# A change to a kernel

A Trainium2 kernel in raw Bass. Each change is traced through the code before it is run; then its result is given, and at the end why.

## The inputs

From the reference program:

~~~python
D_MODEL = 1024
BATCH = 1
SEQ = 256
DEPTH = 2
EPS = 1e-6
ROPE_THETA = 10000.0
N_BRANCH = 3
LRU_WIDTH = 512
LRU_BLOCKS = 8
LRU_BLOCK = LRU_WIDTH // LRU_BLOCKS
LRU_CONV = 4
LRU_C = 8.0
RET_HEADS = 8
RET_DK = 64
RET_DV = 64
RET_CHUNK = 128
MLA_HEADS = 8
MLA_Q_RANK = 384
MLA_KV_RANK = 256
MLA_NOPE = 64
MLA_ROPE = 32
MLA_V = 64
ATTN_BLOCK = 128
D_FF = 2816
FFN_CONV = 3
IN_SIZES = (LRU_WIDTH, LRU_WIDTH,
            RET_HEADS * RET_DK, RET_HEADS * RET_DK, RET_HEADS * RET_DV, RET_HEADS * RET_DV,
            MLA_Q_RANK, MLA_KV_RANK, MLA_ROPE,
            N_BRANCH * D_MODEL)
N_IN = (2 * LRU_WIDTH + 2 * RET_HEADS * RET_DK + 2 * RET_HEADS * RET_DV
        + MLA_Q_RANK + MLA_KV_RANK + MLA_ROPE + N_BRANCH * D_MODEL)
kernel_name = "hybrid_lru_retention_mla_convglu"
~~~

The reference program's inputs, by name, type and shape:

~~~text
x: float32 [1, 256, 1024]
c: float32 [1, 1024]
positions: int32 [1, 256]
ada_w: float32 [2, 1024, 6144]
ada_b: float32 [2, 6144]
mix_pre_g: float32 [2, 1024]
mix_post_g: float32 [2, 1024]
w_in: float32 [2, 1024, 6816]
lru_conv_w: float32 [2, 4, 512]
lru_conv_b: float32 [2, 512]
lru_wa: float32 [2, 8, 64, 64]
lru_ba: float32 [2, 512]
lru_wx: float32 [2, 8, 64, 64]
lru_bx: float32 [2, 512]
lru_lambda: float32 [2, 512]
lru_wo: float32 [2, 512, 1024]
ret_wo: float32 [2, 512, 1024]
mla_q_norm_g: float32 [2, 384]
mla_w_uq: float32 [2, 384, 768]
mla_kv_norm_g: float32 [2, 256]
mla_w_ukv: float32 [2, 256, 1024]
mla_wo: float32 [2, 512, 1024]
w_out: float32 [2, 1024, 1024]
ffn_pre_g: float32 [2, 1024]
ffn_post_g: float32 [2, 1024]
ffn_w_up: float32 [2, 1024, 5632]
ffn_conv_w: float32 [2, 3, 5632]
ffn_conv_b: float32 [2, 5632]
ffn_w_down: float32 [2, 2816, 1024]
~~~

## The kernel

This version passes the check below. Parts that the changes do not touch are left out, as marked.

~~~python
from contextlib import ExitStack
import numpy as np
import concourse.bass as bass
from concourse import mybir
P = 128
F32 = mybir.dt.float32
F32R = mybir.dt.float32r
I32 = mybir.dt.int32
ACT = mybir.ActivationFunctionType
ALU = mybir.AluOpType
AX_X = mybir.AxisListType.X
EPS = 1e-6
ROPE_THETA = 10000.0
LRU_C = 8.0
RING = 3
# ... lines 16 to 21 left out
    def at(self, l, k):
        return l * self.n + k
def constants(seq):
# ... lines 25 to 31 left out
        half = dim // 2
# ... lines 33 to 44 left out
    diag = np.where(np.arange(P)[None, :] <= np.arange(P)[:, None], 0.0, -1e30)
# ... lines 46 to 48 left out
    eps = np.full((P, 1), EPS)
# ... lines 50 to 62 left out
def vectors(inputs):
    L = inputs["ada_b"].shape[0]
# ... lines 65 to 70 left out
def trunk_kernel(nc, A, consts, out):
    L, N_ADA, D = A["ada_rows"].shape
    T = A["x"].shape[1]
    DK = D // P
    TC = T // P
    FF = A["ffn_w_down"].shape[1]
    NFF = FF // P
# ... lines 78 to 81 left out
    QK, KVK = QR // P, KVR // P
# ... lines 83 to 95 left out
    J = {}
    def block(name, src, k, cols):
        J[name] = len(mixer_blocks)
# ... lines 99 to 124 left out
    NM = len(mixer_blocks)
    PAIRS = NFF // 2
    NB = NM + 3 * PAIRS
# ... lines 128 to 136 left out
        before = [b for b in range(j) if SLOT[b] == SLOT[j]]
        return before[-1] if before else max(b for b in range(NB) if SLOT[b] == SLOT[j]) - NB
    ctx = ExitStack()
    with ctx:
        def sb(name, shape, dt=F32):
            return ctx.enter_context(nc.sbuf_tensor(name, shape, dt))
        def sem(name):
            return ctx.enter_context(nc.semaphore(name))
        def sig(name, per_layer):
            return Sig(sem(name), per_layer)
        PS = ctx.enter_context(nc.psum_tensor("banks", [P, 8, 512], F32))
        raw = sb("raw", [P, RING, 2048])
# ... lines 149 to 151 left out
        h32 = sb("h32", [P, DK, T])
        h_hi = sb("h_hi", [P, DK, T], F32R)
        h_lo = sb("h_lo", [P, DK, T], F32R)
        adw = sb("adw", [P, 2, D])
        cbc = sb("cbc", [P, D])
        mraw = sb("mraw", [P, 3 * DK])
# ... lines 158 to 162 left out
        mod = sb("mod", [P, 24])
        hscale = sb("hscale", [P, DK])
        gcol = sb("gcol", [P, DK])
        st = sb("st", [P, 16])
        sums, part = sb("sums", [P, 2, TC, 2]), sb("part", [P, 2, TC])
        diag = sb("diag", [P, TC, P])
# ... lines 169 to 173 left out
        AB = sb("AB", [P, 8, T])
        CD = sb("CD", [P, 8, T])
        EF = sb("EF", [P, 8, T])
# ... lines 177 to 187 left out
        pos_i = kr[:].bitcast(I32)
# ... lines 189 to 192 left out
        inv_ret, inv_mla, eps, q_eps, tiny = (piece(2 * P + i, 1) for i in range(5))
# ... lines 194 to 197 left out
        col = {**COL, "-8sp": P + 120, "8sp": P + 124}
        def PC(l, name, i=0, n=1):
            return par[:, l, col[name] + i:col[name] + i + n]
# ... lines 201 to 203 left out
        blk_used = sig("blk_used", NB)
        NT = 3 * DK
        ADA0 = 2 * DK
        c_in, cst_in, pos_in, x_in, vec_in = (sem(n) for n in ("c_in", "cst_in", "pos_in", "x_in", "vec_in"))
# ... lines 208 to 213 stand in the diff
        sp_a, sp_d = sem("sp_act"), sem("sp_dve")
        adw_in = [sem(f"adw_in{i}") for i in range(2)]
        ada_red = sig("ada_red", 2 * NT)
        tick, sp_tick = sem("pool_tick"), sem("sp_tick")
        mod_evac, mod_ready = sig("mod_evac", 2), sig("mod_ready", 2)
# ... lines 219 to 225 stand in the diff
        wbd_in = sig("wbd_in", 64)
        v_ps, v_ev = sig("v_ps", 1), sig("v_ev", 2)
        g_th, g_ev = sig("g_th", 2), sig("g_ev", 2)
# ... lines 229 to 255 left out
        f_gl, f_t, f_hi, f_lo = (sig(n, PAIRS) for n in ("f_gl", "f_t", "f_hi", "f_lo"))
        out_done = sem("out_done")
        def ada0_buf(t):
            def half(b, i):
                return b[:, 4 * i:4 * i + 4, :].rearrange("p a b -> p (a b)")
# ... lines 261 to 266 stand in the diff
            eng.wait_ge(blk_used.s, blk_used.at(l, RING + j + 1))
        def gate_bank(m):
            return 4 if m == 0 else (6, 5)[m % 2]
        def block_shape(t, j):
            _, k, cols = mixer_blocks[j]
            return t[:, SLOT[j], 0:k * cols].rearrange("p (k n) -> p k n", k=k)
# ... lines 273 to 291 left out
        def rope_rows(h):
            r = (64 if h % 2 == 0 else 0) + 32 * (h % 4 // 2)
            return slice(r, r + 32)
        def ffn_shape(t, slot, kind):
            k = 2 if kind == "down" else DK
            return t[:, slot, :].rearrange("p (k n) -> p k n", k=k)
        blk = ctx.enter_context(nc.Block())
# ... lines 299 to 319 stand in the diff
                        continue
                    sp.wait_ge(lo_ready.s, lo_ready.at(l, RING + previous(j) + 1))
                    if l == 0 and j in (1, 2):
                        sp.wait_ge(ada0_red, (6, 9)[j - 1])
                    sp.sem_inc(sp_tick, 1)
                    sp.dma_start(block_shape(raw, j), src(l)).then_inc(slot_in(j).s, 16)
                    if j == 4:
                        sp.wait_ge(wbd_zero, 1)
                        for m, name in enumerate(("lru_wa", "lru_wx")):
                            for b in range(2):
                                blockw = A[name][bass.ds(l, 1)].rearrange("a (i b) h k -> (a b) h i k", b=2)[b]
                                sp.dma_start(wbd[64 * b:64 * b + 64, m, :, 64 * b:64 * b + 64], blockw).then_inc(wbd_in.s, 16)
                def up(l, c0, n):
                    return A["ffn_w_up"][bass.ds(l, 1)].rearrange("a (k p) n -> p (a k) n", p=P)[:, :, bass.ds(c0, n)]
                def load(j_wait, slot, kind, src):
                    sp.wait_ge(lo_ready.s, lo_ready.at(l, j_wait))
                    sp.sem_inc(sp_tick, 1)
                    sp.dma_start(ffn_shape(raw, slot, kind), src).then_inc(raw_in[slot].s, 16)
# ... lines 338 to 347 left out
            for n in range(2 * TC):
                c, cols = n // 2, slice(512 * (n % 2), 512 * (n % 2) + 512)
                sp.wait_ge(x_ready.s, x_ready.at(L, n + 1))
                sp.dma_start(out_v[:, c, cols], x[:, c, cols]).then_inc(out_done, 16)
            sp.wait_ge(out_done, 32 * TC)
# ... lines 353 to 371 left out
        def _(act):
# ... lines 373 to 377 left out
            def sines(first):
                act.wait_ge(ang_ready, 1 + first // 2)
                for t in (sinr, cosr, sinm, cosm)[first:first + 2]:
                    A_(t[:], t[:], ACT.Sin).then_inc(trig_ready, 1)
            def softplus_exp():
                act.wait_ge(sp_d, 2)
                A_(spt[:, 2], spt[:, 1], ACT.Exp, scale=-1.0).then_inc(sp_a, 1)
# ... lines 385 to 387 left out
            def split_hi(l, j, dst, src):
                act.wait_ge(slot_in(j).s, slot_in(j).at(l, 16 * (NTH[j] + 1)))
                act.wait_ge(blk_used.s, blk_used.at(l, RING + previous(j) + 1))
                A_(dst, src, ACT.Copy).then_inc(hi_ready.s, 1)
            def split_block(l, j):
                if j == J[("c", 2)]:
                    r = block_shape(raw, j)
                    d = w_hi[:, SLOT[j], :].rearrange("p (k n) -> p k n", k=DK)
                    act.wait_ge(slot_in(j).s, slot_in(j).at(l, 16 * (NTH[j] + 1)))
                    act.wait_ge(blk_used.s, blk_used.at(l, RING + previous(j) + 1))
                    A_(d[:, :, 0:P], r[:, :, 0:P], ACT.Copy)
                    A_(d[:, :, P:2 * P].rearrange("p k (q n) -> p k q n", q=4),
                       r[:, :, P:P + 32].unsqueeze(2).to_broadcast([P, DK, 4, 32]), ACT.Copy).then_inc(hi_ready.s, 1)
                elif j == J[("ukv", 0)]:
                    act.wait_ge(slot_in(j).s, slot_in(j).at(l, 16 * (NTH[j] + 1)))
                    act.wait_ge(blk_used.s, blk_used.at(l, RING + previous(j) + 1))
                    for d, r in zip(kv_parts(w_hi, j, True), kv_parts(raw, j, False)):
                        a = A_(d, r, ACT.Copy)
                    a.then_inc(hi_ready.s, 1)
                elif j in (J[("uq", 0)], J[("uq", 1)]):
                    act.wait_ge(slot_in(j).s, slot_in(j).at(l, 16 * (NTH[j] + 1)))
                    act.wait_ge(blk_used.s, blk_used.at(l, RING + previous(j) + 1))
                    for d, r in zip(uq_parts(w_hi, j, True), uq_parts(raw, j, False)):
                        a = A_(d, r, ACT.Copy)
                    a.then_inc(hi_ready.s, 1)
                elif j < NM:
# ... lines 414 to 443 stand in the diff
                    product_done(act, l, NM - 1 if ph == 0 else NB - 1)
                else:
                    act.wait_ge(y_ps.s, y_ps.at(l, 3 * ph + 2 * c + half + 1))
                junk = (CD, AB)[c][:].rearrange("p a b -> p (a b)")[:, 512 * half:512 * half + 512]
                A_(junk, PS[:, 2 * c + half, :], ACT.Square, accum_out=sums[:, 1, c, half:half + 1]).then_inc(p_ss.s, 1)
                act.wait_ge(p_ss.s, p_ss.at(l, 2 * n + half + 1))
                if half == 0:
                    A_(part[:, 1, c:c + 1], sums[:, 1, c, 0:1], ACT.Identity, scale=1.0 / D, bias=eps).then_inc(p_pt.s, 1)
                else:
                    act.wait_ge(p_pt.s, p_pt.at(l, n + 1))
                    A_(st[:, 8 + c:9 + c], sums[:, 1, c, 1:2], ACT.Sqrt, scale=1.0 / D,
                       bias=part[:, 1, c:c + 1]).then_inc(p_sq.s, 1)
            def half_end(l, ph, first):
                post_square(l, ph, 0, 0)
                post_square(l, ph, 0, 1)
                if l == L - 1 and ph == 1:
# ... lines 460 to 494 stand in the diff
                product_done(act, l, J[("v", 1)])
                A_(flat2(CD, 1), PS[:, 3, :], ACT.Copy).then_inc(v_ev.s, 1)
                for j in range(4, 9):
                    split_block(l, j)
                    if l == 0 and j in (4, 8):
                        sines((0, 2)[j // 8])
                for i in range(2):
                    product_done(act, l, J[("lx", i)])
                    for t in (2 * i, 2 * i + 1):
                        a = A_(EF[:, t, :], PS[:, (3, 1)[i], T * (t % 2):T * (t % 2) + T], ACT.Identity,
                               scale=PC(l, "lru_conv_w", 12 + t), bias=PC(l, "lru_conv_b", t))
# ... lines 506 to 509 left out
                def lru_gates(i):
                    for n in (2 * i, 2 * i + 1):
                        act.wait_ge(lr_ps.s, lr_ps.at(l, n + 1))
                        for b in range(2):
                            t = 2 * (n % 2) + b
                            a = A_(h32[:, (4 if i == 0 else 0) + t, :], PS[:, (5, 0, 3, 1)[n], T * b:T * b + T], ACT.Sigmoid,
                                   bias=PC(l, "lru_ba" if i == 0 else "lru_bx", t))
# ... lines 517 to 524 left out
                A_(flat2(tmp, 0), PS[:, 4, :], ACT.Square).then_inc(c_sq.s, 1)
# ... lines 526 to 617 left out
                def softmax_exp(p):
                    act.wait_ge(s_neg.s, s_neg.at(l, p + 1))
                    for b in range(2):
                        for c, cols in enumerate((slice(0, P), slice(P, 3 * P))):
                            a = A_(pbuf[:, b, cols], pbuf[:, b, cols], ACT.Exp, scale=lat_rc[:, c:c + 1],
                                   bias=sneg[:, c, b:b + 1], accum_out=ssum[:, c, 2 * p + b:2 * p + b + 1])
# ... lines 624 to 634 left out
                def lru_high():
                    act.wait_ge(l_o.s, l_o.at(l, 1))
                    A_(ob_hi[:, 0:4, :], EF[:, 4:8, :], ACT.Copy).then_inc(l_ohi.s, 1)
                def merged_hi(i):
# ... lines 639 to 643 left out
                    A_(flat2(ob_hi if i < 2 else oa_hi, i % 2), flat2(h32, i), ACT.Copy, scale=0.5).then_inc(m_hi.s, 1)
                for m in range(12):
# ... lines 646 to 655 left out
                    if m % 2 == 1:
                        split_block(l, j + RING + 2)
# ... lines 658 to 664 left out
                merged_hi(2)
                merged_hi(3)
                split_block(l, NM - 1)
                act.wait_ge(st_zero, 1)
# ... lines 669 to 675 stand in the diff
                        act.wait_ge(f_t.s, f_t.at(l, i))
                    for b in range(2):
                        a = A_(EF[:, 2 * part + b, :], PS[:, 4 + part, T * b:T * b + T], ACT.Identity,
                               scale=par[:, l, bass.ds(i * 2 + col["tap2"] + NFF * (1 - part) + b, 1)],
                               bias=par[:, l, bass.ds(i * 2 + col["ffn_conv_b"] + NFF * (1 - part) + b, 1)])
                    a.then_inc(up_c0.s, 1)
                def gelu(i):
                    act.wait_ge(up_c.s, up_c.at(l, i * 2 + 1))
                    A_(flat2(EF, 0), flat2(EF, 0), ACT.Gelu_apprx_tanh).then_inc(f_gl.s, 1)
                def hidden_hi(i, half=0):
                    act.wait_ge(f_t.s, f_t.at(l, i + 1))
                    A_(flat2(oa_hi, half), flat2(tmp, 0), ACT.Copy).then_inc(f_hi.s, 1)
                def ffn_split(i, part):
                    slot = SLOT[NM + 2 + part]
                    j = i * 3 + (NM + 2 + part)
                    act.wait_ge(raw_in[slot].s, raw_in[slot].at(l, i * 16 + 16 * (NTH[NM + 2 + part] + 1)))
                    act.wait_ge(blk_used.s, blk_used.at(l, j + 1))
                    A_(w_hi[:, slot, :], raw[:, slot, :], ACT.Copy).then_inc(hi_ready.s, 1)
# ... lines 694 to 721 left out
        def _(dve):
# ... lines 723 to 745 left out
            def softplus(stage):
# ... lines 747 to 752 left out
                elif stage == 1:
                    dve.wait_ge(sp_a, 1)
                    V.tensor_scalar(spt[:, 3], spt[:, 2], 1.0, None, ALU.add).then_inc(sp_d, 1)
                    dve.wait_ge(sp_d, 3)
                    step(V.tensor_scalar(spt[:, 6], spt[:, 3], 1.0, None, ALU.subtract))
                    step(V.tensor_tensor(spt[:, 6], spt[:, 2], spt[:, 6], ALU.subtract))
                    step(V.reciprocal(spt[:, 7], spt[:, 3]))
                    step(V.tensor_tensor(spt[:, 6], spt[:, 6], spt[:, 7], ALU.mult))
                    step(V.scalar_tensor_tensor(spt[:, 6], spt[:, 5], 0.0, spt[:, 6], ALU.max, ALU.add))
                else:
                    dve.wait_ge(sp_a, 2)
                    step(V.tensor_tensor(spt[:, 6], spt[:, 6], spt[:, 4], ALU.add))
                    for l0 in range(L):
                        for name, sign in (("-8sp", -LRU_C), ("8sp", LRU_C)):
                            ins = V.tensor_scalar(par[:, l0, col[name]:col[name] + WK], spt[:, 6, WK * l0:WK * l0 + WK], sign,
                                                  None, ALU.mult)
# ... lines 769 to 777 stand in the diff
                dve.wait_ge(adw_in[n % 2], (l * NT + n // 2 + 1) * 16)
                V.scalar_tensor_tensor(adw[:, n % 2, :], adw[:, n % 2, :], 1.0, cbc[:], ALU.mult, ALU.mult,
                                       accum_out=mraw[:, n % NT:n % NT + 1]).then_inc(ada_red.s, 1)
            V.memset(st[:, 12:16], 0.0).then_inc(st_zero, 1)
            def split_lo(l, j, dst, whole, hi):
                dve.wait_ge(hi_ready.s, hi_ready.at(l, j + 1))
                V.tensor_tensor(dst, whole, hi, ALU.subtract).then_inc(lo_ready.s, 1)
            def split_block(l, j):
                if j == J[("c", 2)]:
                    r = block_shape(raw, j)
                    h = w_hi[:, SLOT[j], :].bitcast(F32).rearrange("p (k n) -> p k n", k=DK)
                    d = w_lo[:, SLOT[j], :].rearrange("p (k n) -> p k n", k=DK)
                    dve.wait_ge(hi_ready.s, hi_ready.at(l, j + 1))
                    V.tensor_tensor(d[:, :, 0:P], r[:, :, 0:P], h[:, :, 0:P], ALU.subtract)
                    V.tensor_tensor(d[:, :, P:2 * P].rearrange("p k (q n) -> p k q n", q=4),
                                    r[:, :, P:P + 32].unsqueeze(2).to_broadcast([P, DK, 4, 32]),
                                    h[:, :, P:2 * P].rearrange("p k (q n) -> p k q n", q=4),
                                    ALU.subtract).then_inc(lo_ready.s, 1)
                elif j == J[("ukv", 0)]:
                    dve.wait_ge(hi_ready.s, hi_ready.at(l, j + 1))
                    for d, r, h in zip(kv_parts(w_lo, j, True), kv_parts(raw, j, False), kv_parts(w_hi, j, "read")):
                        v = V.tensor_tensor(d, r, h, ALU.subtract)
                    v.then_inc(lo_ready.s, 1)
                elif j in (J[("uq", 0)], J[("uq", 1)]):
                    dve.wait_ge(hi_ready.s, hi_ready.at(l, j + 1))
                    for d, r, h in zip(uq_parts(w_lo, j, True), uq_parts(raw, j, False), uq_parts(w_hi, j, "read")):
                        v = V.tensor_tensor(d, r, h, ALU.subtract)
                    v.then_inc(lo_ready.s, 1)
                elif j < NM:
                    _, k, cols = mixer_blocks[j]
                    n = k * cols
                    s = SLOT[j]
                    split_lo(l, j, w_lo[:, s, 0:n], raw[:, s, 0:n], w_hi[:, s, 0:n].bitcast(F32))
                else:
                    s = SLOT[j]
                    split_lo(l, j, w_lo[:, s, :], raw[:, s, :], w_hi[:, s, :].bitcast(F32))
            def inverse_rms(l, n, c):
                dve.wait_ge(n_sq.s, n_sq.at(l, n + 1))
                V.reciprocal(st[:, 4 + c:5 + c], st[:, 2 + c:3 + c]).then_inc(n_rs.s, 1)
                dve.wait_ge(n_rs.s, n_rs.at(l, n + 1))
                V.tensor_scalar(diag[:, c, :], ident, st[:, 4 + c:5 + c], None, ALU.mult).then_inc(n_dg.s, 1)
            def shift_scale(l, ph):
                dve.wait_ge(ada_red.s, l * (2 * NT) + NT * ph)
                V.tensor_tensor(mod[:, 0:2 * DK], mraw[:, DK:3 * DK], PC(l, "ada_b", 24 * ph, 2 * DK),
                                ALU.add).then_inc(mod_evac.s, 1)
# ... lines 823 to 842 stand in the diff
                                ALU.add).then_inc(gate_evac.s, 1)
                dve.wait_ge(gate_evac.s, gate_evac.at(l, ph + 1))
                V.tensor_tensor(gcol[:], mod[:, 2 * DK:], PC(l, ("mix_post_g", "ffn_post_g")[ph], 0, DK),
                                ALU.mult).then_inc(gcol_ready.s, 1)
            def gated(l, ph, c, half):
                cols = slice(512 * half, 512 * half + 512)
                dve.wait_ge(grow_ev.s, grow_ev.at(l, 2 * ph + half + 1))
                dve.wait_ge(p_ss.s, p_ss.at(l, 4 * ph + 2 * c + half + 1))
                y = (CD, AB)[c][:].rearrange("p a b -> p (a b)")[:, cols]
                V.tensor_tensor(y, PS[:, 2 * c + half, :], grow[:, cols], ALU.mult).then_inc(p_y.s, 1)
            def residual(l, ph, c):
                n = 2 * ph + c
                dve.wait_ge(p_sq.s, p_sq.at(l, n + 1))
                V.reciprocal(st[:, 10 + c:11 + c], st[:, 8 + c:9 + c]).then_inc(p_rs.s, 1)
                dve.wait_ge(p_rs.s, p_rs.at(l, n + 1))
                for half in range(2):
                    cols = slice(512 * half, 512 * half + 512)
                    dve.wait_ge(p_y.s, p_y.at(l, 2 * n + half + 1))
                    y = (CD, AB)[c][:].rearrange("p a b -> p (a b)")[:, cols]
                    V.scalar_tensor_tensor(x[:, c, cols], y, st[:, 10 + c:11 + c], x[:, c, cols], ALU.mult,
                                           ALU.add).then_inc(x_ready.s, 1)
            def half_end(l, ph, first):
                last = l == L - 1 and ph == 1
                l2, n2 = (l, 2) if ph == 0 else (l + 1, 0)
                if not last:
                    shift_scale(l2, 1 - ph)
                gated(l, ph, 0, 0)
                gated(l, ph, 0, 1)
                residual(l, ph, 0)
                if last:
                    gated(l, ph, 1, 0)
# ... lines 874 to 894 stand in the diff
                return t[:].unsqueeze(1).to_broadcast([P, 2, T])
# ... lines 896 to 916 stand in the diff
                    product_done(dve, l, J[("q", 0)] + i)
                    if i >= 2:
                        dve.wait_ge(rot_ps.s, rot_ps.at(l, i - 1))
                    two = tmp[:, 2 * (i % 2):2 * (i % 2) + 2, :]
                    V.tensor_tensor(AB[:, 2 * i:2 * i + 2, :], rope_bank(i), twice(cosr), ALU.mult).then_inc(rot_c.s, 1)
                    V.tensor_tensor(two, rope_bank(i), twice(sinr), ALU.mult).then_inc(rot_t.s, 1)
                def rope_sum(i):
                    dve.wait_ge(rot_ps.s, rot_ps.at(l, i + 1))
                    dve.wait_ge(rot_c.s, rot_c.at(l, i + 1))
                    V.tensor_tensor(AB[:, 2 * i:2 * i + 2, :], AB[:, 2 * i:2 * i + 2, :], rope_bank(i), ALU.add).then_inc(rope.s, 1)
                mixer_split(l, 3)
                if l == 0:
                    dve.wait_ge(pos_in, 16)
# ... lines 930 to 1103 left out
                def attended_low(c):
                    dve.wait_ge(m_ohi.s, m_ohi.at(l, c + 1))
                    cs = slice(P * c, P * c + P)
# ... lines 1107 to 1125 left out
                def merged_lo(i):
                    dve.wait_ge(m_hi.s, m_hi.at(l, i + 1))
                    hi, lo = (ob_hi, ob_lo) if i < 2 else (oa_hi, oa_lo)
                    V.scalar_tensor_tensor(flat2(lo, i % 2), flat2(h32, i), 0.5, flat2(hi, i % 2).bitcast(F32), ALU.mult,
                                           ALU.subtract).then_inc(m_lo.s, 1)
                for m in range(12):
# ... lines 1132 to 1149 left out
                    if m % 2 == 1:
                        split_block(l, j + RING + 1)
                        split_block(l, j + RING + 2)
# ... lines 1153 to 1156 left out
                    if m in (9, 10):
                        merged_lo(m - 9)
                merged_lo(2)
                merged_lo(3)
# ... lines 1161 to 1167 stand in the diff
                        d = 2 - tap
                        for b in range(2):
                            v = V.scalar_tensor_tensor(
                                EF[:, 2 * part + b, d:T], PS[:, 4 + part, T * b:T * b + T - d],
                                par[:, l, bass.ds(i * 2 + col[f"tap{tap}"] + NFF * (1 - part) + b, 1)],
                                EF[:, 2 * part + b, d:T], ALU.mult, ALU.add)
# ... lines 1174 to 1178 left out
                def hidden(i):
                    dve.wait_ge(f_gl.s, f_gl.at(l, i + 1))
                    dve.wait_ge(up_c.s, up_c.at(l, i * 2 + 2))
                    V.tensor_tensor(flat2(tmp, 0), flat2(EF, 1), flat2(EF, 0), ALU.mult).then_inc(f_t.s, 1)
                def hidden_lo(i, half=0):
                    dve.wait_ge(f_hi.s, f_hi.at(l, i + 1))
                    V.tensor_tensor(flat2(oa_lo, half), flat2(tmp, 0), flat2(oa_hi, half).bitcast(F32), ALU.subtract).then_inc(f_lo.s, 1)
                def ffn_split(i, part):
                    slot = SLOT[NM + 2 + part]
                    dve.wait_ge(hi_ready.s, hi_ready.at(l, i * 3 + (NM + 3 + part)))
                    V.tensor_tensor(w_lo[:, slot, :], raw[:, slot, :], w_hi[:, slot, :].bitcast(F32), ALU.subtract).then_inc(lo_ready.s, 1)
# ... lines 1190 to 1199 left out
                def ffn_sum(i, b):
                    dve.wait_ge(adw_in[b], i * 16 + ((l * NT + NT // 2 + 2) * 16))
                    V.scalar_tensor_tensor(adw[:, b, :], adw[:, b, :], 1.0, cbc[:], ALU.mult, ALU.mult,
                                           accum_out=mraw[:, bass.ds(i * 2 + (2 + b), 1)]).then_inc(ada_red.s, 1)
# ... lines 1204 to 1224 left out
                    ada_sum(l, 2 * NT - 2)
                conv(i * 2 + 1, 1, i)
                hidden(i)
# ... lines 1228 to 1234 stand in the diff
            MM = nc.tensor.matmul
            def mm3(ps, w_pair, a_pair, first, last, weights_move=False):
                (wh, wl), (ah, al) = w_pair, a_pair
                for n, (w, a) in enumerate(((wh, al), (wl, ah), (wh, ah))):
                    lhs, rhs = (a, w) if weights_move else (w, a)
                    ins = MM(ps, lhs, rhs, start=first and n == 0, stop=last and n == 2)
                return ins
            pe.wait_ge(cst_in, 16)
            def flat2(t, i):
                return t[:, 2 * i:2 * i + 2, :].rearrange("p a b -> p (a b)")
# ... lines 1245 to 1254 stand in the diff
                for k in range(4):
                    g = gcol[:, 4 * i + k:4 * i + k + 1].to_broadcast([P, P])
                    ins = MM(PS[:, bank, P * k:P * k + P], g, ident, start=True, stop=True)
                ins.then_inc(grow_ps.s, 1)
            def weights(j):
                return block_shape(w_hi, j), block_shape(w_lo, j)
            def ready(l, j):
                pe.wait_ge(lo_ready.s, lo_ready.at(l, RING + j + 1))
            def h_pair(k, cs=slice(0, T)):
                return h_hi[:, k, cs], h_lo[:, k, cs]
            def two_tiles(l, j, bank):
                ready(l, j)
                if j == J[("c", 2)]:
                    wh, wl = (t[:, SLOT[j], :].rearrange("p (k n) -> p k n", k=DK) for t in (w_hi, w_lo))
                else:
                    wh, wl = weights(j)
                for b in range(2):
                    for k in range(DK):
                        ins = mm3(PS[:, bank, T * b:T * b + T],
                                  (wh[:, k, P * b:P * b + P], wl[:, k, P * b:P * b + P]), h_pair(k), k == 0, k == DK - 1)
                ins.then_inc(blk_used.s, 1)
# ... lines 1276 to 1299 stand in the diff
                    if i == 0:
                        pe.wait_ge(tables_in, 16)
                        pe.wait_ge(v_ev.s, v_ev.at(l, 2))
                    pe.wait_ge(rot_c.s, rot_c.at(l, i + 1))
                    pe.wait_ge(rot_t.s, rot_t.at(l, i + 1))
                    MM(PS[:, (2, 4, 5, 0)[i], :], rot_r, flat2(tmp, i % 2), start=True, stop=True).then_inc(rot_ps.s, 1)
# ... lines 1306 to 1327 left out
                def ret_score(h):
                    r = slice(64 * (h % 2), 64 * (h % 2) + 64)
                    q, k = AB[r, h // 2, :], AB[r, 4 + h // 2, :]
                    bank = (5, 0)[h % 2]
# ... lines 1332 to 1383 left out
                def uq(i):
                    j = J[("uq", i)]
                    ready(l, j)
                    wh, wl = weights(j)
# ... lines 1388 to 1391 left out
                    for t in range(3):
                        ps = PS[:, (2, 6)[i], T * t:T * t + T] if t < 2 else PS[:, 4, T * i:T * i + T]
                        cols = slice(P * t, P * t + P)
# ... lines 1395 to 1410 left out
                wh, wl = (t[:, SLOT[j], :].rearrange("p (k two n) -> p k two n", k=KVK, two=2) for t in (w_hi, w_lo))
# ... lines 1412 to 1441 left out
                for c in range(TC):
                    pe.wait_ge(uk_ev.s, uk_ev.at(l, c + 1))
                    for k in range(KVK):
                        cs = slice(P * c, P * c + P)
# ... lines 1446 to 1466 left out
                def mla_av(p):
                    pe.wait_ge(s_tev.s, s_tev.at(l, p + 1))
                    v = CD[:, 4:8, :].rearrange("p (c a) b -> p c (a b)", c=2)
                    for h in (2 * p, 2 * p + 1):
                        pt, cols = ptb[:, h % 2, :], slice(64 * h, 64 * h + 64)
# ... lines 1472 to 1481 left out
                def merge_y(b, i, wj):
# ... lines 1483 to 1485 left out
                    wh, wl = weights(wj)
                    oh, ol = ((oa_hi, oa_lo), (ob_hi, ob_lo), (oa_hi, oa_lo))[b]
                    for t in range(2):
                        cols = slice(P * (2 * (i % 2) + t), P * (2 * (i % 2) + t) + P)
# ... lines 1490 to 1493 left out
                def merge_gate(m):
# ... lines 1495 to 1498 left out
                    wh, wl = weights(gj)
# ... lines 1500 to 1548 left out
                def out_proj(i, c):
                    hi, lo = (ob_hi, ob_lo) if i < 2 else (oa_hi, oa_lo)
                    wh, wl = weights(J[("out", i)])
                    cs = slice(P * c, P * c + P)
                    for half in range(2):
                        ns = slice(512 * half, 512 * half + 512)
                        for k in range(2):
                            kk = 2 * (i % 2) + k
# ... lines 1557 to 1569 left out
                def up_proj(n, part, slot, j_done):
                    pe.wait_ge(lo_ready.s, lo_ready.at(l, j_done))
                    wh, wl = ffn_shape(w_hi, slot, "up"), ffn_shape(w_lo, slot, "up")
# ... lines 1573 to 1577 left out
                def down_proj(i, slot, j_done, first, last, c, pair_half=0):
# ... lines 1579 to 1581 left out
                    wh, wl = ffn_shape(w_hi, slot, "down"), ffn_shape(w_lo, slot, "down")
                    cs = slice(P * c, P * c + P)
                    for half in range(2):
                        ns = slice(512 * half, 512 * half + 512)
                        for k in range(2):
                            kk = 2 * pair_half + k
# ... lines 1588 to 1644 left out
~~~

## The check

Each version is built for the chip and then run in the instruction-level simulator with its race detector on. The run must end, and the outputs must be finite and agree with the reference within bounds. A version can fail by a data race, a semaphore race, a deadlock, NaN or inf, wrong values, a read of memory that it has not written, or a refusal by the build. The simulator fills memory that was never written with NaN and refuses most reads of bytes that still belong to an earlier tile. The race detector takes semaphore waits and drains, with what follows from them, as order. Queue order serves between TensorE's matmuls and transposes, except in the row-tile case below; on another engine it does not order a compute instruction's write after an earlier compute instruction's read, whatever the distance. It also counts as data races, when nothing orders them, two engines on one PSUM bank and 32-partition quadrant, reads included; two matmuls from different row tiles of one tiling mode into one bank and quadrant; and two Pool instructions in which different Q7 cores both read or both write the same 16 partitions, the cores being counted from each operand's start partition. A wait on an engine's compute instruction covers its earlier compute instructions. Most reads of SBUF or PSUM bytes last written under another tensor's name are refused, padding included.

## Change 1, to the kernel above

~~~diff
--- before.py
+++ after.py
@@ -208,6 +208,7 @@
         tables_in = sem("tables_in")
         ada_in = [sem(f"ada_in{i}") for i in range(ADA0 // 2)]
         ada0_red, wbd_zero = sem("ada0_red"), sem("wbd_zero")
+        mod0_evac, mod0_ready = sem("mod0_evac"), sem("mod0_ready")
         sig_c, c_ready, pro = sem("sig_c"), sem("c_ready"), sem("pro_dve")
         st_zero = sem("st_zero")
         ang_ready, trig_ready = sem("ang_ready"), sem("trig_ready")
@@ -219,7 +220,7 @@
         gate_evac, gcol_ready = sig("gate_evac", 2), sig("gcol_ready", 2)
         x_ready = sig("x_ready", 8)
         n_ss, n_pt, n_sq, n_rs, n_dg = sig("n_ss", 8), sig("n_pt", 4), sig("n_sq", 4), sig("n_rs", 4), sig("n_dg", 4)
-        n_tp, n_ha, n_hd, n_hi, n_lo = sig("n_tp", 8), sig("n_ha", 4), sig("n_hd", 4), sig("n_hi", 8), sig("n_lo", 8)
+        n_tp, n_ha, n_hd, n_hi, n_lo = (sig(n, 8) for n in ("n_tp", "n_ha", "n_hd", "n_hi", "n_lo"))
         grow_ps, grow_ev = sig("grow_ps", 4), sig("grow_ev", 4)
         y_ps = sig("y_ps", 6)
         p_ss, p_pt, p_sq, p_rs, p_y = sig("p_ss", 8), sig("p_pt", 4), sig("p_sq", 4), sig("p_rs", 4), sig("p_y", 8)
@@ -261,6 +262,10 @@
             return (half(EF, 0), adw[:, 0, :], half(EF, 1), raw[:, 1, 0:D], adw[:, 1, :], raw[:, 1, D:2 * D], raw[:, 2, 0:D], grow[:],
                     raw[:, 2, D:2 * D], half(h32, 0), half(h32, 1), half(AB, 0), half(CD, 0), half(EF, 0), half(AB, 1),
                     half(CD, 1))[t]
+        FIRST = [8 * part + 4 * half + k for half in range(2) for k in range(4) for part in range(2)]
+        ACT_BANK, DVE_BANK = ((4, 5), (0, 1)), ((6, 7), (3, 2))
+        def h_step(l, n, c, half):
+            return 2 * half + c + 1 if l == 0 and n < 2 else 2 * n + half + 1
         def slot_in(j):
             return raw_in[SLOT[j]]
         def product_done(eng, l, j):
@@ -299,21 +304,21 @@
         @blk.sync
         def _(sp):
             sp.dma_start(cbc[:], A["c"][0, :].partition_broadcast(P)).then_inc(c_in, 16)
-            sp.dma_start(pos_i, A["positions"][0, :].partition_broadcast(P)).then_inc(pos_in, 16)
             sp.dma_start(cst[:, 0:NFIRST], consts[:, 0:NFIRST]).then_inc(cst_in, 16)
-            for t in range(ADA0):
-                if t == 13:
+            for n, t in enumerate(FIRST):
+                if n == 13:
                     sp.wait_ge(ada0_red, 1)
-                if t == 14:
+                if n == 14:
                     sp.wait_ge(c_ready, 1)
-                sp.dma_start(ada0_buf(t), A["ada_rows"][0, P * t:P * t + P, :]).then_inc(ada_in[t // 2], 16)
-                if t == 1:
+                sp.dma_start(ada0_buf(n), A["ada_rows"][0, P * t:P * t + P, :]).then_inc(ada_in[n // 2], 16)
+                if n == 1:
                     sp.dma_start(x[:], A["x"].rearrange("o (c p) d -> p (o c) d", p=P)).then_inc(x_in, 16)
-                if t == 3:
+                if n == 3:
                     sp.dma_start(par[:], A["vectors"]).then_inc(vec_in, 16)
-                if t == 13:
+                if n == 7:
                     j, (src, k, cols) = 0, mixer_blocks[0]
                     sp.dma_start(block_shape(raw, j), src(0)).then_inc(slot_in(j).s, 16)
+            sp.dma_start(pos_i, A["positions"][0, :].partition_broadcast(P)).then_inc(pos_in, 16)
             for l in range(L):
                 for j, (src, k, cols) in enumerate(mixer_blocks):
                     if l == 0 and j == 0:
@@ -414,30 +419,30 @@
                     split_hi(l, j, block_shape(w_hi, j), block_shape(raw, j))
                 else:
                     split_hi(l, j, w_hi[:, SLOT[j], :], raw[:, SLOT[j], :])
-            def mean_square(l, n, c):
+            def square(l, n, c, half):
                 junk = (lat, tmp)[c][:].rearrange("p a b -> p (a b)")
-                for half in range(2):
-                    cols = slice(512 * half, 512 * half + 512)
-                    act.wait_ge(x_ready.s, x_ready.at(l, 2 * n + half + 1))
-                    A_(junk[:, cols], x[:, c, cols], ACT.Square, accum_out=sums[:, 0, c, half:half + 1]).then_inc(n_ss.s, 1)
-                    act.wait_ge(n_ss.s, n_ss.at(l, 2 * n + half + 1))
-                    if half == 0:
-                        A_(part[:, 0, c:c + 1], sums[:, 0, c, 0:1], ACT.Identity, scale=1.0 / D, bias=eps).then_inc(n_pt.s, 1)
-                act.wait_ge(n_pt.s, n_pt.at(l, n + 1))
-                A_(st[:, 2 + c:3 + c], sums[:, 0, c, 1:2], ACT.Sqrt, scale=1.0 / D, bias=part[:, 0, c:c + 1]).then_inc(n_sq.s, 1)
-            def modulate(l, n, c):
+                cols = slice(512 * half, 512 * half + 512)
+                act.wait_ge(x_ready.s, x_ready.at(l, 2 * n + half + 1))
+                A_(junk[:, cols], x[:, c, cols], ACT.Square, accum_out=sums[:, 0, c, half:half + 1]).then_inc(n_ss.s, 1)
+                act.wait_ge(n_ss.s, n_ss.at(l, 2 * n + half + 1))
+                if half == 0:
+                    A_(part[:, 0, c:c + 1], sums[:, 0, c, 0:1], ACT.Identity, scale=1.0 / D, bias=eps).then_inc(n_pt.s, 1)
+                else:
+                    act.wait_ge(n_pt.s, n_pt.at(l, n + 1))
+                    A_(st[:, 2 + c:3 + c], sums[:, 0, c, 1:2], ACT.Sqrt, scale=1.0 / D, bias=part[:, 0, c:c + 1]).then_inc(n_sq.s, 1)
+            def modulate(l, n, c, half):
                 cs = slice(P * c, P * c + P)
-                act.wait_ge(n_tp.s, n_tp.at(l, 2 * n + 1))
-                for k in range(4):
-                    a = A_(h32[:, k, cs], PS[:, (4, 0)[c], P * k:P * k + P], ACT.Identity,
+                act.wait_ge(n_tp.s, n_tp.at(l, 2 * n + half + 1))
+                for i in range(2):
+                    k = 4 * half + i
+                    a = A_(h32[:, k, cs], PS[:, ACT_BANK[c][half], P * i:P * i + P], ACT.Identity,
                            scale=hscale[:, k:k + 1], bias=mod[:, k:k + 1])
                 a.then_inc(n_ha.s, 1)
-            def h_high(l, n, c):
-                cs = slice(P * c, P * c + P)
-                for half, ready in enumerate((n_ha, n_hd)):
-                    act.wait_ge(ready.s, ready.at(l, n + 1))
-                    ks = slice(4 * half, 4 * half + 4)
-                    A_(h_hi[:, ks, cs], h32[:, ks, cs], ACT.Copy).then_inc(n_hi.s, 1)
+            def h_high(l, n, c, half):
+                cs, ks = slice(P * c, P * c + P), slice(4 * half, 4 * half + 4)
+                act.wait_ge(n_ha.s, n_ha.at(l, h_step(l, n, c, half)))
+                act.wait_ge(n_hd.s, n_hd.at(l, h_step(l, n, c, half)))
+                A_(h_hi[:, ks, cs], h32[:, ks, cs], ACT.Copy).then_inc(n_hi.s, 1)
             def post_square(l, ph, c, half):
                 n = 2 * ph + c
                 if (c, half) == (1, 1):
@@ -460,35 +465,56 @@
                     post_square(l, ph, 1, 0)
                     post_square(l, ph, 1, 1)
                     return
-                l2, n2 = (l, 2) if ph == 0 else (l + 1, 0)
-                mean_square(l2, n2, 0)
+                l2, n = (l, 2) if ph == 0 else (l + 1, 0)
+                square(l2, n, 0, 0)
+                square(l2, n, 0, 1)
                 post_square(l, ph, 1, 0)
                 post_square(l, ph, 1, 1)
                 act.wait_ge(mod_ready.s, mod_ready.at(l, ph + 2))
-                modulate(l2, n2, 0)
-                h_high(l2, n2, 0)
-            def half_start(l, ph, first):
-                n = 2 * ph + 1
-                if l + ph > 0:
-                    mean_square(l, n, 1)
-                modulate(l, n, 1)
-                h_high(l, n, 1)
-                split_block(l, first + 1)
-                split_block(l, first + 2)
+                if ph == 0:
+                    modulate(l2, n, 0, 0)
+                    modulate(l2, n, 0, 1)
+                    square(l2, n + 1, 1, 0)
+                    square(l2, n + 1, 1, 1)
+                    h_high(l2, n, 0, 0)
+                    h_high(l2, n, 0, 1)
+                else:
+                    split_block(l2, 1)
+                    modulate(l2, n, 0, 0)
+                    h_high(l2, n, 0, 0)
+                    modulate(l2, n, 0, 1)
+                    square(l2, n + 1, 1, 0)
+                    h_high(l2, n, 0, 1)
+                    square(l2, n + 1, 1, 1)
+                for half in range(2):
+                    modulate(l2, n + 1, 1, half)
+                    h_high(l2, n + 1, 1, half)
+                if ph == 0:
+                    split_block(l2, first + 1)
+                split_block(l2, first + 2)
             def gate_rows(l, ph, i, bank):
                 act.wait_ge(grow_ps.s, grow_ps.at(l, 2 * ph + i + 1))
                 A_(grow[:, 512 * i:512 * i + 512], PS[:, bank, :], ACT.Copy).then_inc(grow_ev.s, 1)
             def flat2(t, i):
                 return t[:, 2 * i:2 * i + 2, :].rearrange("p a b -> p (a b)")
-            mean_square(0, 0, 0)
-            mean_square(0, 1, 1)
+            for c in range(TC):
+                square(0, c, c, 0)
+                square(0, c, c, 1)
+            act.wait_ge(mod0_ready, 1)
+            modulate(0, 0, 0, 0)
+            modulate(0, 1, 1, 0)
+            h_high(0, 0, 0, 0)
+            split_block(0, 0)
+            h_high(0, 1, 1, 0)
             act.wait_ge(mod_ready.s, 1)
-            modulate(0, 0, 0)
-            split_block(0, 0)
-            h_high(0, 0, 0)
+            modulate(0, 0, 0, 1)
+            modulate(0, 1, 1, 1)
+            h_high(0, 0, 0, 1)
+            h_high(0, 1, 1, 1)
+            split_block(0, 1)
+            split_block(0, 2)
             act.dma_start(cst[:, NFIRST:NCONST], consts[:, NFIRST:NCONST]).then_inc(tables_in, 16)
             for l in range(L):
-                half_start(l, 0, 0)
                 act.wait_ge(v_ps.s, v_ps.at(l, 1))
                 A_(flat2(CD, 0), PS[:, 6, :], ACT.Copy).then_inc(v_ev.s, 1)
                 split_block(l, 3)
@@ -669,7 +695,6 @@
                 A_(st[:, 14:15], st[:, 12:13], ACT.Sqrt)
                 split_block(l, NM)
                 half_end(l, 0, NM)
-                half_start(l, 1, NM)
                 def conv(n, part, i, first=False):
                     product_done(act, l, NM + part if first else i * 3 + (NM - 1 + part))
                     if not first:
@@ -769,9 +794,10 @@
                     ins.then_inc(sp_d, 1)
             dve.wait_ge(c_ready, 1)
             def ada0_tiles(first, last):
-                for t in range(first, last):
-                    dve.wait_ge(ada_in[t // 2], 32)
-                    V.scalar_tensor_tensor(ada0_buf(t), ada0_buf(t), 1.0, cbc[:], ALU.mult, ALU.mult,
+                for n in range(first, last):
+                    t = FIRST[n]
+                    dve.wait_ge(ada_in[n // 2], 32)
+                    V.scalar_tensor_tensor(ada0_buf(n), ada0_buf(n), 1.0, cbc[:], ALU.mult, ALU.mult,
                                            accum_out=mraw[:, DK + t:DK + t + 1]).then_inc(ada0_red, 1)
             ada0_tiles(0, 6)
             def ada_sum(l, n):
@@ -823,20 +849,18 @@
                 dve.wait_ge(mod_evac.s, mod_evac.at(l, ph + 1))
                 V.scalar_tensor_tensor(hscale[:], mod[:, 8:16], 1.0, PC(l, ("mix_pre_g", "ffn_pre_g")[ph], 0, DK), ALU.add,
                                        ALU.mult).then_inc(mod_ready.s, 1)
-            def modulate(l, n, c):
-                bank = (5, 1)[c]
+            def modulate(l, n, c, half):
                 cs = slice(P * c, P * c + P)
-                dve.wait_ge(n_tp.s, n_tp.at(l, 2 * n + 2))
-                for k in range(4, DK):
-                    v = V.tensor_scalar(h32[:, k, cs], PS[:, bank, P * (k - 4):P * (k - 3)],
+                dve.wait_ge(n_tp.s, n_tp.at(l, 2 * n + half + 1))
+                for i in range(2):
+                    k = 4 * half + 2 + i
+                    v = V.tensor_scalar(h32[:, k, cs], PS[:, DVE_BANK[c][half], P * i:P * i + P],
                                         hscale[:, k:k + 1], mod[:, k:k + 1], ALU.mult, ALU.add)
                 v.then_inc(n_hd.s, 1)
-            def h_low(l, n, c):
-                cs = slice(P * c, P * c + P)
-                for half in range(2):
-                    ks = slice(4 * half, 4 * half + 4)
-                    dve.wait_ge(n_hi.s, n_hi.at(l, 2 * n + half + 1))
-                    V.tensor_tensor(h_lo[:, ks, cs], h32[:, ks, cs], h_hi[:, ks, cs].bitcast(F32), ALU.subtract).then_inc(n_lo.s, 1)
+            def h_low(l, n, c, half):
+                cs, ks = slice(P * c, P * c + P), slice(4 * half, 4 * half + 4)
+                dve.wait_ge(n_hi.s, n_hi.at(l, h_step(l, n, c, half)))
+                V.tensor_tensor(h_lo[:, ks, cs], h32[:, ks, cs], h_hi[:, ks, cs].bitcast(F32), ALU.subtract).then_inc(n_lo.s, 1)
             def gate_column(l, ph):
                 dve.wait_ge(ada_red.s, l * (2 * NT) + (NT * ph + DK))
                 V.tensor_tensor(mod[:, 2 * DK:], mraw[:, 0:DK], PC(l, "ada_b", 24 * ph + 2 * DK, DK),
@@ -874,21 +898,29 @@
                     gated(l, ph, 1, 1)
                     residual(l, ph, 1)
                     return
+                if ph == 1:
+                    split_block(l2, 0)
                 gated(l, ph, 1, 0)
                 inverse_rms(l2, n2, 0)
                 gated(l, ph, 1, 1)
                 residual(l, ph, 1)
                 dve.wait_ge(mod_ready.s, mod_ready.at(l, ph + 2))
-                modulate(l2, n2, 0)
-                h_low(l2, n2, 0)
-            def half_start(l, ph, first):
-                n = 2 * ph + 1
-                if l + ph > 0:
-                    inverse_rms(l, n, 1)
-                modulate(l, n, 1)
-                h_low(l, n, 1)
-                split_block(l, first + 1)
-                split_block(l, first + 2)
+                modulate(l2, n2, 0, 0)
+                modulate(l2, n2, 0, 1)
+                if ph == 0:
+                    inverse_rms(l2, n2 + 1, 1)
+                h_low(l2, n2, 0, 0)
+                h_low(l2, n2, 0, 1)
+                if ph == 1:
+                    split_block(l2, 1)
+                    inverse_rms(l2, n2 + 1, 1)
+                modulate(l2, n2 + 1, 1, 0)
+                modulate(l2, n2 + 1, 1, 1)
+                h_low(l2, n2 + 1, 1, 0)
+                h_low(l2, n2 + 1, 1, 1)
+                if ph == 0:
+                    split_block(l2, first + 1)
+                split_block(l2, first + 2)
             def flat2(t, i):
                 return t[:, 2 * i:2 * i + 2, :].rearrange("p a b -> p (a b)")
             def twice(t):
@@ -896,21 +928,43 @@
             dve.wait_ge(cst_in, 16)
             inverse_rms(0, 0, 0)
             inverse_rms(0, 1, 1)
-            ada0_tiles(6, ADA0)
+            ada0_tiles(6, 8)
+            dve.wait_ge(ada0_red, 8)
+            dve.wait_ge(vec_in, 16)
+            def halves(t, half):
+                return t.rearrange("p (a b) -> p a b", a=2)[:, :, 4 * half:4 * half + 4]
+            V.tensor_tensor(halves(mod[:, 0:2 * DK], 0), halves(mraw[:, DK:3 * DK], 0), halves(PC(0, "ada_b", 0, 2 * DK), 0),
+                            ALU.add).then_inc(mod0_evac, 1)
+            dve.wait_ge(mod0_evac, 1)
+            V.scalar_tensor_tensor(hscale[:, 0:4], mod[:, 8:12], 1.0, PC(0, "mix_pre_g", 0, 4), ALU.add,
+                                   ALU.mult).then_inc(mod0_ready, 1)
+            dve.wait_ge(mod0_ready, 1)
+            modulate(0, 0, 0, 0)
+            modulate(0, 1, 1, 0)
+            ada0_tiles(8, 10)
+            h_low(0, 0, 0, 0)
+            split_block(0, 0)
+            h_low(0, 1, 1, 0)
+            ada0_tiles(10, ADA0)
             dve.wait_ge(ada0_red, ADA0)
-            dve.wait_ge(vec_in, 16)
-            shift_scale(0, 0)
+            V.tensor_tensor(halves(mod[:, 0:2 * DK], 1), halves(mraw[:, DK:3 * DK], 1), halves(PC(0, "ada_b", 0, 2 * DK), 1),
+                            ALU.add).then_inc(mod_evac.s, 1)
+            dve.wait_ge(mod_evac.s, 1)
+            V.scalar_tensor_tensor(hscale[:, 4:8], mod[:, 12:16], 1.0, PC(0, "mix_pre_g", 4, 4), ALU.add,
+                                   ALU.mult).then_inc(mod_ready.s, 1)
             dve.wait_ge(mod_ready.s, 1)
-            modulate(0, 0, 0)
-            split_block(0, 0)
-            h_low(0, 0, 0)
+            modulate(0, 0, 0, 1)
+            modulate(0, 1, 1, 1)
+            h_low(0, 0, 0, 1)
+            h_low(0, 1, 1, 1)
+            split_block(0, 1)
+            split_block(0, 2)
             mixer_sums = {j: n for n, j in enumerate((3, 5, 7, 8, 9, 10, 11, 12, 14, 16))}
             def mixer_split(l, j):
                 split_block(l, j)
                 if j in mixer_sums:
                     ada_sum(l, mixer_sums[j])
             for l in range(L):
-                half_start(l, 0, 0)
                 def rope_bank(i):
                     return PS[:, (2, 4, 5, 0)[i], :].rearrange("p (a b) -> p a b", a=2)
                 def rope_parts(i):
@@ -1161,7 +1215,6 @@
                 split_block(l, NM - 1)
                 split_block(l, NM)
                 half_end(l, 0, NM)
-                half_start(l, 1, NM)
                 def conv(n, part, i, first=False):
                     dve.wait_ge(up_c0.s, up_c0.at(l, n + 1))
                     for tap in (1, 0):
@@ -1228,7 +1281,6 @@
                 hidden_lo(i, 1)
                 if l + 1 < L:
                     ada_sum(l, 2 * NT - 1)
-                    split_block(l + 1, 0)
                 half_end(l, 1, 0)
         @blk.tensor
         def _(pe):
@@ -1245,10 +1297,10 @@
             def to_features(l, n, c):
                 pe.wait_ge(n_dg.s, n_dg.at(l, n + 1))
                 for half in range(2):
-                    bank = (4, 0)[c] + half
                     for k in range(4):
                         kk = 4 * half + k
-                        ins = MM(PS[:, bank, P * k:P * k + P], x[:, c, P * kk:P * kk + P], diag[:, c, :], start=True, stop=True)
+                        bank, i = (ACT_BANK if k < 2 else DVE_BANK)[c][half], k % 2
+                        ins = MM(PS[:, bank, P * i:P * i + P], x[:, c, P * kk:P * kk + P], diag[:, c, :], start=True, stop=True)
                     ins.then_inc(n_tp.s, 1)
             def gate_rows(l, ph, i, bank):
                 pe.wait_ge(gcol_ready.s, gcol_ready.at(l, ph + 1))
@@ -1276,24 +1328,28 @@
             to_features(0, 0, 0)
             to_features(0, 1, 1)
             for l in range(L):
-                pe.wait_ge(mod_ready.s, mod_ready.at(l, 1))
-                for c in range(TC):
-                    for i in range(2):
-                        j = J[("v", i)]
-                        if c == 0:
-                            if i == 1 and l > 0:
-                                to_features(l, 1, 1)
-                            ready(l, j)
-                        pe.wait_ge(n_lo.s, n_lo.at(l, 2 * c + i + 1))
-                        wh, wl = weights(j)
-                        for k in range(4):
-                            kk = 4 * i + k
-                            ins = mm3(PS[:, (6, 3)[c], :], (wh[:, k, :], wl[:, k, :]), h_pair(kk, slice(P * c, P * c + P)),
-                                      kk == 0, kk == DK - 1, weights_move=True)
-                        if c == 1:
-                            ins.then_inc(blk_used.s, 1)
-                        elif i == 1:
-                            ins.then_inc(v_ps.s, 1)
+                def v_product(c, i):
+                    j = J[("v", i)]
+                    ready(l, j)
+                    pe.wait_ge(n_lo.s, n_lo.at(l, h_step(l, c, c, i)))
+                    wh, wl = weights(j)
+                    for k in range(4):
+                        kk = 4 * i + k
+                        ins = mm3(PS[:, (6, 3)[c], :], (wh[:, k, :], wl[:, k, :]), h_pair(kk, slice(P * c, P * c + P)),
+                                  kk == 0, kk == DK - 1, weights_move=True)
+                    if c == 1:
+                        ins.then_inc(blk_used.s, 1)
+                    elif i == 1:
+                        ins.then_inc(v_ps.s, 1)
+                v_product(0, 0)
+                if l == 0:
+                    v_product(1, 0)
+                    v_product(0, 1)
+                else:
+                    to_features(l, 1, 1)
+                    v_product(0, 1)
+                    v_product(1, 0)
+                v_product(1, 1)
                 for i in range(4):
                     two_tiles(l, J[("q", 0)] + i, (2, 4, 5, 0)[i])
                 def rotate(i):
~~~

### Trace

1. Hunks in order.
 - Semaphores: `mod0_evac`, `mod0_ready` are new. `n_ha`, `n_hd` go from 4 to 8 counts per layer.
 - `FIRST` is a new order of the 16 first-layer modulation rows. `ACT_BANK`, `DVE_BANK` give new PSUM banks, and `h_step` new counts.
 - `sp`: `pos_i` moves last, rows are loaded in `FIRST` order into `ada0_buf(n)`, and block 0 is issued at n == 7.
 - `act`: `square`, `modulate`, `h_high` work per half. `half_start` is folded into `half_end` and a new prologue. Touches `sums`, `part`, `st`, `h32`, `h_hi`, `lat`, `tmp`.
 - `dve`: `ada0_tiles` uses `FIRST`. `modulate`, `h_low` work per half. The prologue now modulates after eight rows. Touches `mod`, `hscale`, `mraw`, `h32`, `h_lo`.
 - `dve`: `split_block(l + 1, 0)` moves into `half_end`.
 - `pe`: `to_features` writes four banks per token chunk. `v_product` replaces the loop nest.

2. `FIRST`. With half outermost, then k, then part, n = 0..7 gives t = 0, 8, 1, 9, 2, 10, 3, 11, and n = 8..15 gives 4, 12, 5, 13, 6, 14, 7, 15. The sums go to `mraw[:, DK + t]`. `halves(mraw[:, DK:3 * DK], 0)` takes columns 0..3 and 8..11 of those 16, exactly the first eight rows. `dve.wait_ge(ada0_red, 8)` covers them, and `vec_in` covers `par`. The arithmetic closes.

3. Counts for layer 0. `h_step` is 2·half + c + 1. The issue order on both engines is (c0,h0), (c1,h0), (c0,h1), (c1,h1), giving 1, 2, 3, 4. Later calls, such as n = 2, half 1, give 2·2+1+1 = 6, and four chunks of two halves end at 8 per layer. This matches `sig(n, 8)`. PE waits on `n_lo` with the same function, so the counts agree.

4. PSUM banks. Does `v_product(0, 0)` meet DVE on bank 6, which DVE reads in `modulate(0, 0, 0, 0)`? PE waits for `n_lo` ≥ 1, from `h_low`, which waits `n_hi`, which ACT raises after waiting `n_hd`. The read is finished. Bank 3 with `v_product(1, 0)`: `n_lo` ≥ 2 stands behind `n_hd` ≥ 2. Banks 7 and 2 have their reads before `n_lo` ≥ 3 and 4. The q and k tiles in banks 2, 4, 5, 0 follow `v_product(1, 1)`, which waits for 4. The prologue banks close.

5. Banks at a half's end. `to_features` for c = 1 now writes 0, 1, 3, 2, and bank 3 held y. Its `n_dg` comes from `inverse_rms`, issued after `residual(l, ph, 1)`, which waits `p_sq` and `p_y`; both readers of banks 2 and 3 are done. For c = 0 banks 6 and 7 are new. `inverse_rms(l2, n2, 0)` follows `gated(l, ph, 0, 1)`, which waited `grow_ev` for both halves, so gate-row copies are over. The PE calls at a half's end lie in left-out lines.

6. `square` for c = 1 now writes `tmp` before `h_high` of c = 0. The last DVE reader of `tmp` in a layer is `hidden_lo`. `square` waits `x_ready` from `residual(l, ph, 1)`, a later DVE instruction, and a wait covers earlier ones. Ordered.

7. Load buffers of the early rows. The tuple in `ada0_buf`, by index: 0 EF low, 1 adw 0, 2 EF high, 3 raw 1 low, 4 adw 1, 5 raw 1 high, 6 raw 2 low, 7 grow, 8 raw 2 high, 9 `half(h32, 0)`, 10 `half(h32, 1)`, 11 AB, 12 CD, 13 EF low, 14 AB, 15 CD. `half(h32, 0)` is `b[:, 0:4, :]`, 4·256 = 1024 elements, that is `h32[:, 0:4, :]`. Row tile n = 9 therefore lands there. `sp` issues it with no wait, since its first waits are at n == 13 and 14, and it signals `ada_in[4]`.

8. Does anything keep modulation off `h32[:, 0:4]` until tile 9 is used? The DVE order is `ada0_tiles(6, 8)`, the first `mod`/`hscale`, then `modulate(0, 0, 0, 0)`, `modulate(0, 1, 1, 0)`, and only then `ada0_tiles(8, 10)`. `modulate(..., half=0)` on DVE has k = 2, 3 and writes `h32[:, 2, cs]` and `h32[:, 3, cs]`; ACT writes k = 0, 1. Waits before them include `ada_in[0..3]` ≥ 32, `ada0_red` ≥ 8, `vec_in`, `mod0_ready` and `n_tp`. None is `ada_in[4]`. The Trainium skill's DMA page states that completion is not FIFO per issuing engine and that only the full 16 means all data landed; here neither engine has waited for tile 9's full count or for any load issued after it. So the DMA write of tile 9 and the modulate writes to the same bytes have no order.

9. What follows even with the DMA landed early. ACT and DVE overwrite tile 9 with h. Then `ada0_tiles(8, 10)` reads `ada0_buf(9)` for n = 9 (t = 12) and writes its product in place: `V.scalar_tensor_tensor(ada0_buf(n), ada0_buf(n), 1.0, cbc[:], ...)`. That destroys `h32[:, 0:4, :]`. ACT's `h_high(0, 0, 0, 0)` waits `n_ha` ≥ 1 and `n_hd` ≥ 1 and reads `h32[:, 0:4, 0:128]`, with no wait on `ada0_red`, so this read is unordered with the in-place write. The `mraw` column of row 12 would also be built from h. In the old order all 16 tiles were summed (`ada0_red` ≥ ADA0) before any `h32` write; that wait is what was lost for the first half.

10. Second half: tile 10 is `h32[:, 4:8]`. `modulate(0, 0, 0, 1)` comes after `ada0_red` ≥ 16 on DVE, and on ACT after `mod_ready` ≥ 1. Closed.

11. Raw slots. Blocks 1 and 2 wait `ada0_red` ≥ 6 and ≥ 9. Slot 1 holds tiles 3 and 5 (six sums), slot 2 tiles 6 and 8 (nine sums). Both match. Block 0 uses slot 0, which no tile uses, so n == 7 is free. Tile 13 reuses EF low after `ada0_red` ≥ 1, tile 0's sum. Closed.

12. Deadlock. DVE stops in `h_low(0, 0, 0, 0)` for ACT's first `h_high`, which needs only `n_hd` ≥ 1, already issued. ACT's `split_block(0, 0)` needs block 0's DMA. In `half_end` with ph == 1, ACT's split of block 1 precedes its modulates, and its blocks depend on earlier `blk_used` counts. No cycle shows; ACT's split of block 0 for the next layer is left out.

13. Weighing. The counts, banks and row order hold. The `h32[:, 0:4]` overlap holds on every schedule: tile 9's DMA and the engines' modulate writes have no ordering, and the ACT read stands unordered against the DVE in-place write. Wrong values would follow too, but the race detector should report first. The forecast is a data race in the prologue on `h32`.

Verdict before the run: it fails with a data race (chance of passing: 3 in 100).

### Result

The version failed with a data race.

~~~text
RaceCondition: Single-core race (core 0)
WRITE(h32) without proper synchronization with prior op WRITE(h32) that updates ada_in4 to 32, but this WRITE only waited on ada_in4 >= 0. The prior op is SDMA packets on HWDGE queue of SP (qSPDynamicHW) engines 0,1,2,3,4,5,6,7,8,9,10,11,12,13,14,15 (#14 on engine 0).
Prior Instruction I-66 :  SP DMACopy out=[dt.float32@h32_set:[[2048, 128], [1, 1024]]] in=[dt.float32@in_ada_rows_set+1572864:[[1024, 128], [1, 1024]]] queue=qSPDynamicHW mode=Copy oob_is_err=True cce_op=AluOpType.bypass single_packet=False ant_dge_precooked=True  update:S[ada_in4]+=16
Current Instruction I-501 : ACT Activation wait:S[n_tp]>=1 out=[dt.float32@h32_set:[[2048, 128], [1, 128]]] in=[dt.float32@banks_set+2048:[[4096, 128], [1, 128]], dt.float32@mod_set:[[24, 128], [1, 1]], dt.float32@hscale_set:[[8, 128], [1, 1]], 0] func=ActivationFunctionType.Identity 
~~~

## Trying a fix

Step 8 found it: I-66's source offset 1572864 is row 1536, hence t = 12, n = 9, `half(h32, 0)`; I-501, reading bank 4, is ACT's first `modulate`, with `ada_in4` waited only to 0. The repair must seat an already-summed tile there: exchange tiles 7 and 9.

~~~diff
--- before.py
+++ after.py
@@ -260,6 +260,6 @@
             def half(b, i):
                 return b[:, 4 * i:4 * i + 4, :].rearrange("p a b -> p (a b)")
-            return (half(EF, 0), adw[:, 0, :], half(EF, 1), raw[:, 1, 0:D], adw[:, 1, :], raw[:, 1, D:2 * D], raw[:, 2, 0:D], grow[:],
-                    raw[:, 2, D:2 * D], half(h32, 0), half(h32, 1), half(AB, 0), half(CD, 0), half(EF, 0), half(AB, 1),
+            return (half(EF, 0), adw[:, 0, :], half(EF, 1), raw[:, 1, 0:D], adw[:, 1, :], raw[:, 1, D:2 * D], raw[:, 2, 0:D], half(h32, 0),
+                    raw[:, 2, D:2 * D], grow[:], half(h32, 1), half(AB, 0), half(CD, 0), half(EF, 0), half(AB, 1),
                     half(CD, 1))[t]
         FIRST = [8 * part + 4 * half + k for half in range(2) for k in range(4) for part in range(2)]
~~~

Tile 7 now sits in `h32[:, 0:4]`. Its load and sum precede `ada0_red` >= 8, hence `mod0_ready` and both engines' modulate writes. Tile 9 in `grow` is summed long before `gate_rows` writes there. No count, raw slot or space total changes. The remaining risk is a second fault that the first one hid, above all in the new banks or the PE order at a half's end, where lines are left out. Chance of passing: 85 in 100.

The patched version passed the check.

The run confirms that exchanging tiles 7 and 9 ends the race, and no second fault showed; the patched version was not run on a chip. The patch cures the fault: tile 7's load and in-place product stand before `ada0_red` ≥ 8. It adds no wait and gives up no part of the change. Tile 10 stays in `h32[:, 4:8, :]`, covered by `ada0_red` ≥ `ADA0`. The forecast's `gate_rows` point leans on left-out calls of `gate_column` and `gate_rows`. The word "must" above is too strong: with `ada0_tiles(8, 10)` moved ahead of the instruction that raises `mod0_ready`, the writes would be ordered as well, but the early modulation would then wait for two more tiles.

## Why change 1 failed

In the passing kernel `dve.wait_ge(ada0_red, ADA0)` preceded `shift_scale` and thus every modulate write to h32, so each borrowed buffer was already consumed.

The rule comes from the message and the Trainium skill's DMA page: an engine's write over an earlier DMA's destination must be ordered after that DMA has landed, which its own full count shows; here nothing that was waited for shows it. A chip would be harmed (not run): a late landing overwrites h, while an early one is overwritten, at least where DVE writes `h32[:, 2:4, :]`, before `ada0_tiles(8, 10)` sums it. Either way the product is written in place over h32 before `h_low(0, 0, 0, 0)` reads it.

The trace in hindsight. The forecast was right, by the right cause. Steps 7 and 8 decided it.

Step 6 is false in part: "`square` for c = 1 now writes `tmp` before `h_high` of c = 0" holds for ph == 0; for ph == 1 `h_high(l2, n, 0, 0)` comes first, and the second square follows both. Step 12 is false where it says "needs only `n_hd` ≥ 1"; `h_high` also waits `n_ha` ≥ 1. Step 9 goes too far where it puts ACT's overwriting of tile 9 before `ada0_tiles(8, 10)`: DVE waits for no `n_ha` there, so only DVE's own `modulate` writes are sure to come first.

Steps 5, 11 and 12 rest partly on left-out PE calls, the `SLOT` map and ACT's block 0 split; the pass of the patched version settles these for the checker.

To carry over. When a consumer is moved ahead of a wait that covered all loads, list every buffer borrowed by the loads and sums still outstanding and check that the earlier work neither reads nor writes one of them, unless something else orders that work after the buffer's last borrowed use.
